# A change to a kernel

A Trainium2 kernel in Tile. Each change is traced through the code before it is run; then its result is given, and at the end why.

## The inputs

From the reference program:

~~~python
D_MODEL = 1024
BATCH = 1
SEQ = 1024
DEPTH = 1
N_META = 16
LEAD = 128
PAD = LEAD - N_META
EPS = 1e-6
GLA_HEADS = 4
GLA_DK = D_MODEL // 2
GLA_DV = D_MODEL
GLA_HK = GLA_DK // GLA_HEADS
GLA_HV = GLA_DV // GLA_HEADS
GLA_RANK = 16
GLA_NORMALIZER = 16.0
GLA_CHUNK = 64
SWA_HQ = 16
SWA_HKV = 2
SWA_HD = 64
SWA_GRP = SWA_HQ // SWA_HKV
SWA_WINDOW = 128
SWA_BLOCK = 128
SSD_DINNER = 2 * D_MODEL
SSD_HEADDIM = 64
SSD_HEADS = SSD_DINNER // SSD_HEADDIM
SSD_GROUPS = 4
SSD_HPG = SSD_HEADS // SSD_GROUPS
SSD_DSTATE = 128
SSD_CONV = 4
SSD_CHUNK = 128
SSD_XBC = SSD_DINNER + 2 * SSD_GROUPS * SSD_DSTATE
N_BRANCH = 3
D_FF = 4 * D_MODEL
IN_SIZES = (GLA_DK, GLA_DK, GLA_DV, GLA_DV, GLA_RANK,
            SWA_HQ * SWA_HD, SWA_HKV * SWA_HD, SWA_HKV * SWA_HD,
            SSD_DINNER, SSD_XBC, SSD_HEADS,
            N_BRANCH * D_MODEL)
N_IN = sum(IN_SIZES)
kernel_name = "hybrid_gla_swa_ssd_gated_merge"
_first_inputs = setup_inputs
~~~

The reference program's inputs, by name, type and shape:

~~~text
x: float32 [1, 1024, 1024]
meta_tokens: float32 [16, 1024]
norm_mix: float32 [1, 1024]
w_in: float32 [1, 1024, 12592]
b_gate: float32 [1, 3072]
gla_w_gate_up: float32 [1, 16, 512]
gla_b_gate_up: float32 [1, 512]
gla_norm: float32 [1, 256]
swa_sinks: float32 [1, 16]
ssd_conv_w: float32 [1, 4, 3072]
ssd_conv_b: float32 [1, 3072]
ssd_dt_bias: float32 [1, 32]
ssd_A_log: float32 [1, 32]
ssd_D: float32 [1, 32]
ssd_norm: float32 [1, 2048]
w_branch_gla: float32 [1, 1024, 1024]
w_branch_swa: float32 [1, 1024, 1024]
w_branch_ssd: float32 [1, 2048, 1024]
w_out: float32 [1, 1024, 1024]
norm_mlp: float32 [1, 1024]
w_mlp_in: float32 [1, 1024, 4096]
w_mlp_out: float32 [1, 4096, 1024]
final_norm: float32 [1024]
~~~

## The kernel

This version passes the check below. Parts that the changes do not touch are left out, as marked.

~~~python
from contextlib import ExitStack
import concourse.bass as bass
import concourse.tile as tile
from concourse import mybir
from concourse.masks import make_identity
from concourse._compat import with_exitstack
F32 = mybir.dt.float32
F32R = mybir.dt.float32r
U32 = mybir.dt.uint32
AF = mybir.ActivationFunctionType
ALU = mybir.AluOpType
PSUM = bass.MemoryType.PSUM
DRAM = bass.MemoryType.DRAM
P = 128
D = 1024
KD = D // P
SEQ = 1024
NM = 16
T = NM + SEQ
NT = SEQ // P
EPS = 1e-6
GQ, GK, GV, GR, GLR = 0, 512, 1024, 2048, 3072
SQ, SK, SV = 3088, 4112, 4240
MZ, MX, MDT, GATE = 4368, 6416, 9488, 9520
MB, MC = MX + 2048, MX + 2560
PIECES = ((0, 346), (346, 346), (692, 348))
CONV_PIECES = ((0, 346), (342, 350), (688, 352))
HALVES = ((NM, 512), (NM + 512, 512))
NEG = -1e38
ZA = 2
FG, FS, FE = (1, 1, 1, 0), (1, 1, 1, 0), (2, 1, 1, 1)
HP = 600
def up(ap, axis, shape):
    return ap.unsqueeze(axis).broadcast_to(shape)
@with_exitstack
def hybrid_layer_kernel(ctx, tc, x, meta_tokens, norm_mix, w_in, b_gate, gla_w_gate_up, gla_b_gate_up,
# ... lines 37 to 40 left out
    sub, add, mult, amax, amin = ALU.subtract, ALU.add, ALU.mult, ALU.max, ALU.min
# ... lines 42 to 45 left out
    const = ctx.enter_context(tc.tile_pool(name="const", bufs=1))
    wp = ctx.enter_context(tc.tile_pool(name="wp", bufs=2))
    dram = ctx.enter_context(tc.tile_pool(name="dram", bufs=1, space=DRAM))
    p1 = ctx.enter_context(ExitStack())
    acc = p1.enter_context(tc.tile_pool(name="acc", bufs=2, space=PSUM))
    sm = ctx.enter_context(tc.tile_pool(name="sm", bufs=4))
    def acc_tile():
        return acc.tile([P, 512], F32, tag="acc", name="acc_ps")
    def bank(pool, tag, bufs):
        return pool.tile([P, 512], F32, tag=tag, name=f"ps_{tag}", bufs=bufs)
    def bank_pool(name):
        return tc.tile_pool(name=name, bufs=1, space=PSUM, reuse_waits="tile")
    ident = const.tile([P, P], F32, name="ident")
    make_identity(nc, ident)
    mhalf = const.tile([P, 8], F32, name="mhalf")
    nc.gpsimd.memset(mhalf, -0.5)
    causal = const.tile([P, P], F32, name="causal")
# ... lines 63 to 66 left out
    def rstd_of(ss, n, name, rows=P, cols=1):
        ms = sm.tile([P, 8], F32, tag="ms", name="ms")
        nc.vector.tensor_scalar(ms[:rows, :cols], ss, 1.0 / n, EPS, op0=mult, op1=add)
        rs = sm.tile([P, 8], F32, tag="rs", name=name)
        nc.gpsimd.tensor_tensor(rs[:rows, :cols], ms[:rows, :cols], mhalf[:rows, :cols], ALU.pow)
        return rs[:rows, :cols]
    vec_src = ((norm_mix, 8), (norm_mlp, 8), (gla_norm, 2), (ssd_norm, 16), (b_gate, 24),
               (gla_b_gate_up, 4), (ssd_conv_b, 24))
    NV = sum(n for _, n in vec_src)
    vecs = const.tile([P, NV], F32, name="vecs")
    cw = const.tile([P, 4, 24], F32, name="cw")
    with tc.tile_pool(name="ld", bufs=1) as ld, bank_pool("bld") as bk:
        rows = ld.tile([P, P], F32, name="vrows")
        r0 = 0
        for src, n in vec_src:
            nc.scalar.dma_start(rows[r0:r0 + n, :], src[0].rearrange("(k p) -> k p", p=P))
            r0 += n
        ps = bank(bk, "a", 2)
        nc.tensor.transpose(out=ps[:, :NV], in_=rows[:NV, :], identity=ident[:NV, :NV])
        nc.vector.tensor_copy(vecs, ps[:, :NV])
        rows2 = ld.tile([P, P], F32, name="vrows2")
        nc.scalar.dma_start(rows2[:96, :], ssd_conv_w[0].rearrange("j (k p) -> (j k) p", p=P))
        ps = bank(bk, "a", 2)
# ... lines 90 to 93 left out
    for nm, (_, n) in zip(("nmix", "nmlp", "ngla", "nssd", "bgate", "bgk", "cb"), vec_src):
        offs[nm] = r0
        r0 += n
    def vec(nm, i):
        return vecs[:, offs[nm] + i:offs[nm] + i + 1]
    ogla = [dram.tile([2, P, SEQ], F32R, name=f"ogla{i}") for i in range(8)]
    oswa = dram.tile([2, D, SEQ], F32R, name="oswa")
    ossd = [dram.tile([2, P, SEQ], F32R, name=f"ossd{i}") for i in range(16)]
    gated = [dram.tile([P, SEQ], F32, name=f"gate{i}") for i in range(24)]
    zd = [dram.tile([SEQ, 512], F32, name=f"zd{i}") for i in range(4)]
    acs_d = dram.tile([32, SEQ], F32, name="acs_d")
    dec_d = dram.tile([32, NT], F32, name="dec_d")
    def w_split(loads, cols):
        raw = wp.tile([P, 2048], F32, tag="raw", name="w_raw")
        loads(raw)
        hi = wp.tile([P, 2048], F32R, tag="whi", name="w_hi")
        lo = wp.tile([P, 2048], F32R, tag="wlo", name="w_lo")
        nc.scalar.copy(hi[:, :cols], raw[:, :cols])
        nc.vector.tensor_tensor(lo[:, :cols], raw[:, :cols], hi[:, :cols].bitcast(F32), sub)
        return hi, lo
    def w_cols(view, ranges):
        tot = sum(n for _, n in ranges)
        def loads(raw):
            rv = raw[:, :KD * tot].rearrange("p (k c) -> p k c", k=KD)
            o = 0
            for c, n in ranges:
                nc.sync.dma_start(rv[:, :, o:o + n], view[:, :, c:c + n])
                o += n
        hi, lo = w_split(loads, KD * tot)
        return (hi[:, :KD * tot].rearrange("p (k c) -> p k c", k=KD),
                lo[:, :KD * tot].rearrange("p (k c) -> p k c", k=KD))
    def mm3(ps, pairs):
        n = len(pairs)
        for i, (lh, ll, rh, rl) in enumerate(pairs):
            nc.tensor.matmul(ps, lhsT=lh, rhs=rh, start=(i == 0), stop=False)
            nc.tensor.matmul(ps, lhsT=lh, rhs=rl, start=False, stop=False)
            nc.tensor.matmul(ps, lhsT=ll, rhs=rh, start=False, stop=(i == n - 1))
    def evac_split(hi, lo, ps, scale):
        nc.scalar.activation(hi, ps, AF.Copy, scale=scale)
        nc.vector.scalar_tensor_tensor(out=lo, in0=ps, scalar=scale, in1=hi.bitcast(F32), op0=mult, op1=sub)
    with p1:
        hp = p1.enter_context(tc.tile_pool(name="hp", bufs=1, side="right"))
        fp = p1.enter_context(tc.tile_pool(name="fp", bufs=2, side="right"))
        hh = [hp.tile([P, T], F32R, name=f"hh{k}") for k in range(KD)]
        hl = [hp.tile([P, T], F32R, name=f"hl{k}") for k in range(KD)]
        def fm(w, off, width, pieces, evac):
            whi, wlo = w
            for c0, n in pieces:
                ps = acc_tile()
                mm3(ps[:width, :n], [(whi[:, k, off:off + width], wlo[:, k, off:off + width],
                                      hh[k][:, c0:c0 + n], hl[k][:, c0:c0 + n]) for k in range(KD)])
                evac(ps[:width, :n], c0, n)
        def tm(w, off, width, c0, n):
            whi, wlo = w
            ps = acc_tile()
            o = ps[:n, :width]
            for k in range(KD):
                h_h, h_l = hh[k][:, c0:c0 + n], hl[k][:, c0:c0 + n]
                nc.tensor.matmul(o, lhsT=h_h, rhs=whi[:, k, off:off + width], start=(k == 0), stop=False)
                nc.tensor.matmul(o, lhsT=h_h, rhs=wlo[:, k, off:off + width], start=False, stop=False)
                nc.tensor.matmul(o, lhsT=h_l, rhs=whi[:, k, off:off + width], start=False, stop=(k == KD - 1))
            return o
        def zgen(g):
            for i in range(2):
                w = w_cols(w_in_v, ((MZ + g * 512 + i * 256, 256),))
                for t in range(NT):
                    st = fp.tile([P, 256], F32, tag="zs", name="zst")
                    nc.scalar.activation(st, tm(w, 0, 256, NM + t * P, P), AF.Silu)
                    nc.sync.dma_start(zd[g][t * P:(t + 1) * P, i * 256:(i + 1) * 256], st)
                    yield
        def ggen():
            for i in range(12):
                w = w_cols(w_in_v, ((GATE + i * 256, 256),))
                for j in range(2):
                    for piece in HALVES:
                        def ev(ps, c0, n, ct=2 * i + j):
                            st = fp.tile([P, 512], F32, tag="gs", name="gst")
                            nc.scalar.activation(st, ps, AF.Identity, bias=vec("bgate", ct))
                            nc.sync.dma_start(gated[ct][:, c0 - NM:c0 - NM + n], st)
                        fm(w, j * P, P, (piece,), ev)
                yield
        zfillers = [zgen(g) for g in range(4)]
        gfiller = ggen()
        def run(it, n):
            for _ in range(n):
                if next(it, 0) == 0:
                    return
        def zfill(n, g=0):
            run(zfillers[g], n)
        def fill(n):
            run(gfiller, n)
        with tc.tile_pool(name="n1", bufs=4) as n1, bank_pool("bn1") as bk:
            def norm_rows(src, rows, nm):
                xt = n1.tile([P, D], F32, tag="xt", name="xt")
                nc.sync.dma_start(xt[:rows], src)
                h = n1.tile([P, D], F32, tag="h", name="h", bufs=6)
                ss = sm.tile([P, 1], F32, tag="ss", name="ss")
                nc.scalar.activation(h[:rows], xt[:rows], AF.Square, accum_out=ss[:rows])
                rs = rstd_of(ss[:rows], D, "rs1", rows)
                nc.vector.tensor_scalar(h[:rows], xt[:rows], rs, None, op0=mult)
                return h
            def half(b):
                hs = [norm_rows(x2d[t * P:(t + 1) * P, :], P, t) for t in range(4 * b, 4 * b + 4)]
                c0, n = HALVES[b]
                for k in range(KD):
                    ps = bank(bk, "a", 6)
                    for t in range(4):
                        nc.tensor.transpose(out=ps[:, t * P:(t + 1) * P], in_=hs[t][:, k * P:(k + 1) * P],
                                            identity=ident)
                    evac_split(hh[k][:, c0:c0 + n], hl[k][:, c0:c0 + n], ps, vec("nmix", k))
# ... lines 204 to 206 left out
            for k in range(KD):
                ps = bank(bk, "a", 6)
                nc.tensor.transpose(out=ps[:, :NM], in_=hm[:NM, k * P:(k + 1) * P], identity=ident[:NM, :NM])
                evac_split(hh[k][:, :NM], hl[k][:, :NM], ps[:, :NM], vec("nmix", k))
            half(1)
            zfill(ZA)
        def gla():
            gc = es.enter_context(tc.tile_pool(name="gc", bufs=1, reuse_waits="tile"))
            gp = es.enter_context(tc.tile_pool(name="gp", bufs=1, reuse_waits="tile"))
            bk = es.enter_context(bank_pool("bgla"))
            wup = gc.tile([16, 512], F32, name="wup")
            nc.scalar.dma_start(wup, gla_w_gate_up[0])
            reset = gc.tile([P, T], F32, name="reset")
# ... lines 220 to 223 left out
            for i in range(3):
                a = gc.tile([P, P], F32, name=f"at{i}")
                nc.gpsimd.memset(a, 0.0)
                ats.append(a)
            for h in range(4):
                z = gp.tile([P, T], F32, tag="z", name="z")
                az = gp.tile([P, T], F32, tag="az", name="az")
# ... lines 231 to 239 left out
                G = gp.tile([P, T], F32, tag="G", name="G")
# ... lines 241 to 247 left out
                eg = gp.tile([P, SEQ], F32, tag="az", name="eg")
                nc.scalar.activation(eg, G[:, NM:], AF.Exp, scale=s16)
                kst = gp.tile([P, 8, 2, 64], F32, tag="kst", name="kst")
                kx = gp.tile([P, 8, 2, 64], F32, tag="kx", name="kx")
                ka = gp.tile([P, 8, 64], F32, tag="ka", name="ka")
                km = gp.tile([P, NM], F32, tag="km", name="km")
# ... lines 254 to 263 left out
                dab = gp.tile([P, 8], F32, tag="dab", name="dab")
# ... lines 265 to 267 left out
                vm = gp.tile([NM, 256], F32, tag="vm", name="vm")
                nc.scalar.copy(vm, tm(wv, 0, 256, 0, NM))
                for t in range(NT):
                    vtt = gp.tile([P, 256], F32, tag="vt", name="vt", bufs=8)
# ... lines 272 to 275 left out
                for t in range(NT):
                    rtt = gp.tile([P, 256], F32, tag="rt", name="rt", bufs=8)
# ... lines 278 to 280 left out
                kT = gp.tile([P, T], F32, tag="z", name="kT")
                def ek(ps, c0, n):
                    nc.scalar.copy(kT[:, c0:c0 + n], ps)
# ... lines 284 to 289 left out
                qd = gp.tile([P, SEQ], F32, tag="qd", name="qd")
                def eq(ps, c0, n):
                    nc.vector.scalar_tensor_tensor(out=qd[:, c0 - NM:c0 - NM + n], in0=ps, scalar=float(P) ** -0.5,
                                                   in1=eg[:, c0 - NM:c0 - NM + n], op0=mult, op1=mult)
                fm(wqk, P, P, HALVES, eq)
                qdr = qd.rearrange("p (a b t) -> p a b t", b=2, t=64)
                qx = gp.tile([P, 8, 2, 64], F32, tag="qx", name="qx")
                nc.gpsimd.tensor_copy(qx[:, :, 0, :], qdr[:, :, 0, :])
                nc.vector.tensor_tensor(qx[:, :, 1, :], qdr[:, :, 1, :], up(egr[:, :, 0, 63], 2, s8), mult)
                ktm = gp.tile([P, 8, P], F32, tag="ktm", name="ktm")
                for b in range(2):
                    ps = bank(bk, "tr", 2)
# ... lines 302 to 305 left out
                kmt = gp.tile([NM, P], F32, tag="kmt", name="kmt")
                ps = bank(bk, "tr", 2)
                nc.tensor.transpose(out=ps[:NM, :P], in_=km, identity=ident)
                nc.scalar.copy(kmt, ps[:NM, :P])
                fill(FG[h])
# ... lines 311 to 314 left out
                S = gp.tile([P, 256], F32, tag="S", name="S", bufs=2)
                nc.vector.tensor_copy(S, ps[:, :256])
                ogs = []
                for p in range(8):
# ... lines 319 to 331 left out
                    if p < 7:
                        psS = bank(bk, "S", 1)
                        nc.tensor.matmul(psS[:, :256], lhsT=ktm[:, p, :], rhs=vt[p], start=True, stop=True)
                        S2 = gp.tile([P, 256], F32, tag="S", name="S", bufs=2)
                        nc.vector.scalar_tensor_tensor(out=S2, in0=S, scalar=dab[:, p:p + 1], in1=psS[:, :256],
                                                       op0=mult, op1=add)
                        S = S2
                    og = gp.tile([P, 256], F32, tag="og", name="og", bufs=5)
                    ss = sm.tile([P, 1], F32, tag="ss", name="gss")
# ... lines 341 to 344 left out
                    if p % 4 == 3:
                        for c in range(2):
                            ps = bank(bk, "tr", 2)
# ... lines 348 to 350 left out
                            st = gp.tile([P, 2, 512], F32R, tag="st", name="gst", bufs=2)
# ... lines 352 to 355 left out
        def swa():
            sc = es.enter_context(tc.tile_pool(name="sc", bufs=1, reuse_waits="tile"))
            sp = es.enter_context(tc.tile_pool(name="sp", bufs=2, reuse_waits="tile"))
            bk = es.enter_context(bank_pool("bswa"))
            sinks = sc.tile([P, 16], F32, name="sinks")
            nc.scalar.dma_start(sinks, swa_sinks[0].partition_broadcast(P))
            m1 = sc.tile([P, 256], F32, name="m1")
            m0 = sc.tile([P, 144], F32, name="m0")
            nc.gpsimd.memset(m1, 0.0)
            nc.gpsimd.memset(m0, 0.0)
            def sel(ap, n, base, cm, step):
                nc.gpsimd.affine_select(out=ap, in_=ap, pattern=[[step, n]], compare_op=ALU.is_ge, fill=NEG,
                                        base=base, channel_multiplier=cm)
# ... lines 369 to 373 left out
            kT = sp.tile([P, T], F32, tag="pe", name="skT")
            vT = sp.tile([P, T], F32, tag="pe", name="svT")
# ... lines 376 to 378 left out
            for s in range(2):
                src, oth = slice(64 * s, 64 * s + 64), slice(64 - 64 * s, 128 - 64 * s)
                kh = sc.tile([P, T], F32R, name=f"kh{s}")
                kl = sc.tile([P, T], F32R, name=f"kl{s}")
# ... lines 383 to 387 left out
            vv = [sc.tile([P, NT, P], F32R, name=f"vv{s}") for s in range(2)]
            vvm = [sc.tile([NM, P], F32R, name=f"vvm{s}") for s in range(2)]
            def vsplit(dst, ps, s):
                nc.scalar.copy(dst[..., 0:64], ps[..., 64 * s:64 * s + 64])
                nc.vector.tensor_tensor(dst[..., 64:128], ps[..., 64 * s:64 * s + 64], dst[..., 0:64].bitcast(F32), sub)
# ... lines 393 to 404 left out
            for s in range(2):
                kh, kl = kk[s]
                for jg in range(2):
                    h0 = 8 * s + 4 * jg
                    w = w_cols(w_in_v, ((SQ + h0 * 64, 256),))
                    qq = [sp.tile([P, SEQ], F32R, tag="qq", name="qq", bufs=6) for _ in range(4)]
                    for j in range(2):
                        def ev(ps, c0, n, j=j):
                            c = slice(c0 - NM, c0 - NM + n)
                            q0, q1 = qq[2 * j][:, c], qq[2 * j + 1][:, c]
                            nc.scalar.activation(q0[0:64], ps[0:64], AF.Copy, scale=0.125)
                            nc.scalar.activation(q1[64:128], ps[64:128], AF.Copy, scale=0.125)
                            nc.vector.scalar_tensor_tensor(out=q0[64:128], in0=ps[0:64], scalar=0.125,
                                                           in1=q0[0:64].bitcast(F32), op0=mult, op1=sub)
                            nc.vector.scalar_tensor_tensor(out=q1[0:64], in0=ps[64:128], scalar=0.125,
                                                           in1=q1[64:128].bitcast(F32), op0=mult, op1=sub)
# ... lines 421 to 425 left out
        def swa_block(sp, bk, sinks, m0, m1, kh, kl, vv, vvm, qq, h0, b):
# ... lines 427 to 431 left out
            pe = sp.tile([P, 4, 256], F32, tag="pe", name="pe")
            mxs = sp.tile([P, 4], F32, tag="mxs", name="mxs")
            zs = sp.tile([P, 4], F32, tag="zs", name="zs")
# ... lines 435 to 445 left out
            es_ = sp.tile([P, 4], F32, tag="es", name="es")
# ... lines 447 to 453 left out
            nc.vector.reciprocal(zs, zs)
            nc.gpsimd.tensor_tensor(pe[:, :, :nk], pe[:, :, :nk], up(zs, 2, [P, 4, nk]), mult)
            pso = bank(bk, "o", 2)
            for ip, (k0, n, v) in enumerate(parts):
# ... lines 458 to 460 left out
                pT = sp.tile([P, 2, 512], F32R, tag="pT", name="pT", bufs=3)
# ... lines 462 to 466 left out
            t = sp.tile([64, 512], F32, tag="ot", name="ot")
            nc.scalar.copy(t, pso[64:128])
            nc.vector.tensor_tensor(t, pso[0:64], t, add)
            st = sp.tile([64, 2, 512], F32R, tag="st", name="sst", bufs=1)
# ... lines 471 to 476 left out
        def ssd(g):
            CH = 512
            zfill(1000, g)
            BF = ep.tile([P, T], F32, tag="BF", name="BF")
            CF = ep.tile([P, T], F32, tag="CF", name="CF")
            BT = ep.tile([P, NT + 1, P], F32, tag="BT", name="BT")
            xT = ep.tile([P, NT + 1, CH], F32, tag="xT", name="xT")
            def conv(w, off, ct, dst):
                def ev(ps, c0, n):
                    lead = 4 if c0 else 0
                    d0, m = c0 + lead, n - lead
                    nc.scalar.activation(dst[:, d0:d0 + m], ps[:, lead:], AF.Identity, scale=cw[:, 3, ct:ct + 1],
                                         bias=vec("cb", ct))
                    for j in range(2, -1, -1):
                        sh = 3 - j
                        o = 0 if lead else sh
                        d = dst[:, d0 + o:d0 + m]
                        nc.vector.scalar_tensor_tensor(out=d, in0=ps[:, lead + o - sh:n - sh], scalar=cw[:, j, ct:ct + 1],
                                                       in1=d, op0=mult, op1=add)
                    nc.scalar.activation(dst[:, d0:d0 + m], dst[:, d0:d0 + m], AF.Silu)
                fm(w, off, P, CONV_PIECES, ev)
            def to_tm(src, dst, c0):
                ps = bank(bk, "tr", 2)
                nc.tensor.transpose(out=ps[:NM, :P], in_=src[:, 0:NM], identity=ident)
                nc.vector.tensor_copy(dst[:NM, NT, c0:c0 + P], ps[:NM, :P])
                for b in range(2):
                    ps = bank(bk, "tr", 2)
                    for i in range(4):
                        t = 4 * b + i
                        nc.tensor.transpose(out=ps[:, i * P:(i + 1) * P], in_=src[:, NM + t * P:NM + (t + 1) * P],
                                            identity=ident)
                    nc.scalar.copy(dst[:, 4 * b:4 * b + 4, c0:c0 + P], ps.rearrange("p (a t) -> p a t", a=4))
            for i in range(2):
                w = w_cols(w_in_v, ((MX + g * CH + i * 256, 256),))
                for j in range(2):
                    xF = ep.tile([P, T], F32, tag="xF", name="xF", bufs=3)
                    conv(w, j * P, 4 * g + 2 * i + j, xF)
                    to_tm(xF, xT, (2 * i + j) * P)
            w = w_cols(w_in_v, ((MB + g * P, P), (MC + g * P, P)))
# ... lines 516 to 518 left out
            s3 = [P, 8, 64]
            def r3(ap):
                return ap.rearrange("p (h c) -> p h c", h=8)
            def tcol(t, a, rows=P):
                return up(tms[:rows, t, a * 32 + 8 * g:a * 32 + 8 * g + 8], 2, [rows, 8, 64])
            xe = ep.tile([P, CH], F32, tag="xe", name="xe", bufs=2)
            nc.vector.tensor_tensor(r3(xe[:NM]), r3(xT[:NM, NT, :]), tcol(NT, 3, NM), mult)
            ps = bank(bk, "y", 3)
            nc.tensor.matmul(ps, lhsT=BT[:NM, NT, :], rhs=xe[:NM], start=True, stop=True)
            S = ep.tile([P, CH], F32, tag="S", name="S", bufs=2)
            nc.vector.tensor_copy(S, ps)
            yns = []
            fill(FE[g])
            hpr = tc.high_priority(offset=HP)
            hpr.__enter__()
            for c in range(NT):
                cs = slice(NM + c * P, NM + (c + 1) * P)
                ab = ep.tile([P, 8, P], F32, tag="ab", name="ab", bufs=2)
                nc.gpsimd.dma_start(ab, acs_d[8 * g:8 * g + 8, c * P:(c + 1) * P].partition_broadcast(P))
                zt = ep.tile([P, CH], F32, tag="zt", name="zt", bufs=2)
                nc.gpsimd.dma_start(zt, zd[g][c * P:(c + 1) * P, :])
                psC = bank(bk, "cb", 1)
                nc.tensor.matmul(psC[:, :P], lhsT=BF[:, cs], rhs=CF[:, cs], start=True, stop=True)
                cb = ep.tile([P, P], F32, tag="cb", name="cb", bufs=2)
                nc.vector.tensor_tensor(cb, psC[:, :P], causal, mult)
                for h in range(8):
                    nc.vector.tensor_scalar(ab[:, h, :], ab[:, h, :], tms[:, c, 32 + 8 * g + h:32 + 8 * g + h + 1], 0.0,
                                            op0=sub, op1=amin)
                nc.scalar.activation(ab, ab, AF.Exp)
                nc.vector.tensor_tensor(ab, ab, up(cb, 1, [P, 8, P]), mult)
                xd = ep.tile([P, CH], F32, tag="xd", name="xd", bufs=2)
                nc.vector.tensor_tensor(r3(xd), r3(xT[:, c, :]), tcol(c, 0), mult)
                psD = bank(bk, "y", 3)
                for h in range(8):
                    nc.tensor.matmul(psD[:, h * 64:(h + 1) * 64], lhsT=ab[:, h, :], rhs=xd[:, h * 64:(h + 1) * 64],
                                     start=True, stop=True)
                psY = bank(bk, "y", 3)
                nc.tensor.matmul(psY, lhsT=CF[:, cs], rhs=S, start=True, stop=True)
                y = ep.tile([P, CH], F32, tag="y", name="y", bufs=2)
                nc.gpsimd.tensor_tensor(r3(y), r3(xT[:, c, :]), up(db[:, 8 * g:8 * g + 8], 2, s3), mult)
                t2 = ep.tile([P, CH], F32, tag="t2", name="t2", bufs=1)
                nc.vector.tensor_tensor(r3(t2), r3(psY), tcol(c, 2), mult)
                nc.vector.tensor_tensor(y, y, psD, add)
                nc.vector.tensor_tensor(y, y, t2, add)
                if c < NT - 1:
                    xe = ep.tile([P, CH], F32, tag="xe", name="xe", bufs=2)
                    nc.gpsimd.tensor_tensor(r3(xe), r3(xT[:, c, :]), tcol(c, 3), mult)
                    psS = bank(bk, "y", 3)
                    nc.tensor.matmul(psS, lhsT=BT[:, c, :], rhs=xe, start=True, stop=True)
                    S2 = ep.tile([P, CH], F32, tag="S", name="S", bufs=2)
                    nc.gpsimd.tensor_tensor(r3(S2), r3(S), up(decb[:, 8 * g:8 * g + 8, c], 2, s3), mult)
                    nc.vector.tensor_tensor(S2, S2, psS, add)
                    S = S2
                nc.vector.tensor_tensor(y, y, zt, mult)
                ss = sm.tile([P, 1], F32, tag="ss", name="yss")
                nc.scalar.activation(zt, y, AF.Square, accum_out=ss)
                rs = rstd_of(ss, CH, "yrs")
                yn = ep.tile([P, CH], F32, tag="yn", name="yn", bufs=2)
                nc.scalar.activation(yn, y, AF.Copy, scale=rs)
                yns.append(yn)
                if c % 2 == 1:
                    for i in range(4):
                        ps = bank(bk, "tr", 2)
                        for u in range(2):
                            nc.tensor.transpose(out=ps[:, u * P:(u + 1) * P],
                                                in_=yns[c - 1 + u][:, i * P:(i + 1) * P], identity=ident)
                        st = ep.tile([P, 2, 256], F32R, tag="st", name="yst", bufs=1)
                        evac_split(st[:, 0, :], st[:, 1, :], ps[:, :256], vec("nssd", 4 * g + i))
                        nc.sync.dma_start(ossd[4 * g + i].bitcast(F32).rearrange("s p t -> p s t")[:, :, (c - 1) * P:(c + 1) * P],
                                          st.bitcast(F32))
            hpr.__exit__(None, None, None)
        es = ExitStack()
        lrT = es.enter_context(tc.tile_pool(name="gl", bufs=1)).tile([16, T], F32, name="lrT")
        tms = hp.tile([P, NT + 1, P], F32, name="tms")
        with tc.tile_pool(name="dtp", bufs=1, reuse_waits="tile") as dp, bank_pool("bdt") as bk:
            def loads(raw):
                rv = raw[:, :KD * 64].rearrange("p (k c) -> p k c", k=KD)
                nc.gpsimd.memset(rv[:, :, 16:32], 0.0)
                nc.sync.dma_start(rv[:, :, 0:16], w_in_v[:, :, GLR:GLR + 16])
                nc.sync.dma_start(rv[:, :, 32:64], w_in_v[:, :, MDT:MDT + 32])
            hi, lo = w_split(loads, KD * 64)
            w = (hi[:, :KD * 64].rearrange("p (k c) -> p k c", k=KD), lo[:, :KD * 64].rearrange("p (k c) -> p k c", k=KD))
            dtb = dp.tile([64, 1], F32, name="dtb")
            nc.scalar.dma_start(dtb[32:64, :], ssd_dt_bias[0].unsqueeze(1))
            an = dp.tile([64, 1], F32, name="an")
# ... lines 604 to 607 left out
            e = dp.tile([64, T], F32, name="dte")
            dt = dp.tile([64, T], F32, name="dt")
            def ev(ps, c0, n):
                nc.scalar.copy(lrT[:, c0:c0 + n], ps[0:16])
                nc.scalar.activation(e[r, c0:c0 + n], ps[r], AF.Abs, bias=dtb[r])
                nc.vector.tensor_scalar(dt[r, c0:c0 + n], ps[r], dtb[r], 0.0, op0=add, op1=amax)
            fm(w, 0, 64, PIECES, ev)
            wv_ = dp.tile([64, T], F32, name="dtw")
            ln = dp.tile([64, T], F32, name="dtl")
# ... lines 617 to 625 left out
            stk = dp.tile([P, T], F32, name="stk")
            nc.vector.tensor_scalar(ln[r], dt[r], an[r], None, op0=mult)
            rst = dp.tile([64, T], F32, name="rst")
# ... lines 629 to 648 left out
        decb = hp.tile([P, 32, NT], F32, name="decb")
        nc.sync.dma_start(decb, dec_d.partition_broadcast(P))
        db = hp.tile([P, 32], F32, name="db")
# ... lines 652 to 656 left out
        with tc.tile_pool(name="ep", bufs=1, reuse_waits="tile") as ep, bank_pool("bssd") as bk:
# ... lines 658 to 660 left out
    with ExitStack() as p2:
        op = p2.enter_context(tc.tile_pool(name="op", bufs=24, reuse_waits="tile"))
        mp = p2.enter_context(tc.tile_pool(name="mp", bufs=8, reuse_waits="tile"))
        tp = p2.enter_context(tc.tile_pool(name="tp", bufs=2, reuse_waits="tile"))
        pp = p2.enter_context(tc.tile_pool(name="pp", bufs=8, space=PSUM, reuse_waits="tile"))
        def ps_tile():
            return pp.tile([P, 512], F32, tag="pp", name="pp_ps")
        def hl_tile():
            return op.tile([P, 2, 512], F32R, tag="o", name="o")
        merged = [mp.tile([P, SEQ], F32, tag="m", name=f"mg{i}") for i in range(8)]
        def mm6(ps, w, j, xs, k, n):
            for t, st, sp_ in ((0, True, False), (1, False, True)):
                lh = w[t][:, k, j * P:(j + 1) * P]
                for b in range(2):
                    nc.tensor.matmul(ps[b], lhsT=lh, rhs=xs[b][:, 0, :], start=(st and k == 0),
                                     stop=(sp_ and k == n - 1))
                    if t == 0:
                        nc.tensor.matmul(ps[b], lhsT=lh, rhs=xs[b][:, 1, :], start=False, stop=False)
        def branch(src, br, wv, first):
            o = []
            for k in range(KD):
                row = []
                for b in range(2):
                    t = hl_tile()
                    nc.gpsimd.dma_start(t, src[k].rearrange("s p t -> p s t")[:, :, b * 512:(b + 1) * 512])
                    row.append(t)
                o.append(row)
            for i in range(4):
                w = w_cols(wv, ((i * 256, 256),))
                pss = [[ps_tile() for _ in range(2)] for _ in range(2)]
                for k in range(KD):
                    for j in range(2):
                        mm6(pss[j], w, j, o[k], k, KD)
                for j in range(2):
                    ct = 2 * i + j
                    for b in range(2):
                        g = tp.tile([P, 512], F32, tag="g", name="g", bufs=4)
                        nc.sync.dma_start(g, gated[8 * br + ct][:, b * 512:(b + 1) * 512])
                        nc.scalar.activation(g, g, AF.Sigmoid)
                        m = merged[ct][:, b * 512:(b + 1) * 512]
                        if first:
                            nc.vector.tensor_tensor(m, pss[j][b], g, mult)
                        else:
                            nc.vector.tensor_tensor(g, pss[j][b], g, mult)
                            nc.gpsimd.tensor_tensor(m, m, g, add)
        def kview(w):
            return w.rearrange("(k p) c -> p k c", p=P)
        branch(ogla, 0, kview(w_branch_gla[0]), True)
        branch([oswa[:, k * P:(k + 1) * P, :] for k in range(KD)], 1, kview(w_branch_swa[0]), False)
        branch(ossd[0:8], 2, kview(w_branch_ssd[0][0:D]), False)
        branch(ossd[8:16], 2, kview(w_branch_ssd[0][D:2 * D]), False)
# ... lines 712 to 720 left out
        for t in range(NT):
            xt = mp.tile([P, D], F32, tag="m", name=f"x2_{t}")
            nc.sync.dma_start(xt, x2d[t * P:(t + 1) * P, :])
            x2.append(xt)
        fnb = tp.tile([P, D], F32, name="fnb", bufs=1)
        nc.sync.dma_start(fnb, final_norm.partition_broadcast(P))
        def tm2(ps, lhs, rhs):
            n = len(lhs)
            for i in range(n):
                x, (rh, rl) = lhs[i], rhs[i]
                nc.tensor.matmul(ps, lhsT=x[:, 0], rhs=rh, start=(i == 0), stop=False)
                nc.tensor.matmul(ps, lhsT=x[:, 0], rhs=rl, start=False, stop=False)
                nc.tensor.matmul(ps, lhsT=x[:, 1], rhs=rh, start=False, stop=(i == n - 1))
# ... lines 734 to 743 left out
        def row_rstd(t, sq):
            ss = sm.tile([P, 1], F32, tag="ss", name="ss2")
            nc.scalar.activation(sq, x2[t], AF.Square, accum_out=ss)
            return rstd_of(ss, D, "rs2")
        h2 = []
        for b in range(2):
            hs = []
            for t in range(4 * b, 4 * b + 4):
                h = tp.tile([P, D], F32, tag="h2", name="h2", bufs=4)
# ... lines 753 to 763 left out
        NB = 16
        for blk in range(NB):
            w = w_cols(wmi_v, ((blk * 256, 256),))
            hid = []
            for j in range(2):
                for b in range(2):
# ... lines 770 to 772 left out
                    rl = tp.tile([P, 512], F32, tag="g", name="rl", bufs=4)
# ... lines 774 to 778 left out
                    hid.append(t)
            def loads(raw, blk=blk):
                nc.sync.dma_start(raw.rearrange("p (k c) -> p k c", k=2), kview(w_mlp_out[0][blk * 256:(blk + 1) * 256, :]))
            wo = w_split(loads, 2048)
            for t in range(NT):
# ... lines 784 to 791 left out
                if blk == NB - 1:
                    y = tp.tile([P, D], F32, tag="h2", name="yout", bufs=4)
# ... lines 794 to 796 left out
_INS = ['x', 'meta_tokens', 'norm_mix', 'w_in', 'b_gate', 'gla_w_gate_up', 'gla_b_gate_up', 'gla_norm',
# ... lines 798 to 800 left out
_OUTS = [((1, 1024, 1024), 'float32')]
def kernel(**inputs):
# ... lines 803 to 809 left out
    for name in _INS:
        a = _np.ascontiguousarray(inputs[name])
        arrays[f"in_{name}_dram"] = a
        args.append(nc.dram_tensor(f"in_{name}_dram", a.shape, _mybir.dt.from_np(a.dtype), kind="ExternalInput").ap())
    for i, (shape, dtype) in enumerate(_OUTS):
        dt = _mybir.dt.from_np(_np.dtype(dtype))
        args.append(nc.dram_tensor(f"out_{i}_dram", shape, dt, kind="ExternalOutput").ap())
# ... lines 817 to 822 left out
~~~

## The check

Each version is built for the chip and then run in the instruction-level simulator with its race detector on. The run must end, and the outputs must be finite and agree with the reference within bounds. A version can fail by a data race, a semaphore race, a deadlock, NaN or inf, wrong values, a read of memory that it has not written, or a refusal by the build. The simulator fills memory that was never written with NaN and refuses most reads of bytes that still belong to an earlier tile. Tile gives a tile its slot at its first write; tiles of one tag take their slots in the order in which the code first writes them, while other ready work may be reordered; a deadlock over slots is found when the kernel is built. The race detector takes semaphore waits and drains, with what follows from them, as order. Queue order serves between TensorE's matmuls and transposes, except in the row-tile case below; on another engine it does not order a compute instruction's write after an earlier compute instruction's read, whatever the distance. It also counts as data races, when nothing orders them, two engines on one PSUM bank and 32-partition quadrant, reads included; two matmuls from different row tiles of one tiling mode into one bank and quadrant; and two Pool instructions in which different Q7 cores both read or both write the same 16 partitions, the cores being counted from each operand's start partition. A wait on an engine's compute instruction covers its earlier compute instructions. Most reads of SBUF or PSUM bytes last written under another tensor's name are refused, padding included.

## Change 1, to the kernel above

~~~diff
--- before.py
+++ after.py
@@ -28,7 +28,7 @@
 HALVES = ((NM, 512), (NM + 512, 512))
 NEG = -1e38
 ZA = 2
-FG, FS, FE = (1, 1, 1, 0), (1, 1, 1, 0), (2, 1, 1, 1)
+FG, FS, FE = (1, 1, 1, 0), (1, 0, 1, 1), (1, 1, 1, 1)
 HP = 600
 def up(ap, axis, shape):
     return ap.unsqueeze(axis).broadcast_to(shape)
@@ -47,7 +47,7 @@
     wp = ctx.enter_context(tc.tile_pool(name="wp", bufs=2))
     dram = ctx.enter_context(tc.tile_pool(name="dram", bufs=1, space=DRAM))
     p1 = ctx.enter_context(ExitStack())
-    acc = p1.enter_context(tc.tile_pool(name="acc", bufs=2, space=PSUM))
+    acc = p1.enter_context(tc.tile_pool(name="acc", bufs=3, space=PSUM))
     sm = ctx.enter_context(tc.tile_pool(name="sm", bufs=4))
     def acc_tile():
         return acc.tile([P, 512], F32, tag="acc", name="acc_ps")
@@ -98,20 +98,30 @@
         return vecs[:, offs[nm] + i:offs[nm] + i + 1]
     ogla = [dram.tile([2, P, SEQ], F32R, name=f"ogla{i}") for i in range(8)]
     oswa = dram.tile([2, D, SEQ], F32R, name="oswa")
-    ossd = [dram.tile([2, P, SEQ], F32R, name=f"ossd{i}") for i in range(16)]
+    ossd = [dram.tile([2, 512, SEQ], F32R, name=f"ossd{g}") for g in range(4)]
     gated = [dram.tile([P, SEQ], F32, name=f"gate{i}") for i in range(24)]
     zd = [dram.tile([SEQ, 512], F32, name=f"zd{i}") for i in range(4)]
     acs_d = dram.tile([32, SEQ], F32, name="acs_d")
     dec_d = dram.tile([32, NT], F32, name="dec_d")
-    def w_split(loads, cols):
+    def w_split(loads, cols, scales=None):
         raw = wp.tile([P, 2048], F32, tag="raw", name="w_raw")
         loads(raw)
         hi = wp.tile([P, 2048], F32R, tag="whi", name="w_hi")
         lo = wp.tile([P, 2048], F32R, tag="wlo", name="w_lo")
-        nc.scalar.copy(hi[:, :cols], raw[:, :cols])
-        nc.vector.tensor_tensor(lo[:, :cols], raw[:, :cols], hi[:, :cols].bitcast(F32), sub)
+        if scales is not None:
+            n = cols // len(scales)
+            for i, sc in enumerate(scales):
+                c = slice(i * n, (i + 1) * n)
+                nc.scalar.activation(hi[:, c], raw[:, c], AF.Copy, scale=sc)
+                nc.vector.scalar_tensor_tensor(out=lo[:, c], in0=raw[:, c], scalar=sc, in1=hi[:, c].bitcast(F32),
+                                               op0=mult, op1=sub)
+            return hi, lo
+        h = cols // 2
+        for c in (slice(0, h), slice(h, cols)):
+            nc.scalar.copy(hi[:, c], raw[:, c])
+            nc.vector.tensor_tensor(lo[:, c], raw[:, c], hi[:, c].bitcast(F32), sub)
         return hi, lo
-    def w_cols(view, ranges):
+    def w_cols(view, ranges, scales=None):
         tot = sum(n for _, n in ranges)
         def loads(raw):
             rv = raw[:, :KD * tot].rearrange("p (k c) -> p k c", k=KD)
@@ -119,7 +129,7 @@
             for c, n in ranges:
                 nc.sync.dma_start(rv[:, :, o:o + n], view[:, :, c:c + n])
                 o += n
-        hi, lo = w_split(loads, KD * tot)
+        hi, lo = w_split(loads, KD * tot, scales)
         return (hi[:, :KD * tot].rearrange("p (k c) -> p k c", k=KD),
                 lo[:, :KD * tot].rearrange("p (k c) -> p k c", k=KD))
     def mm3(ps, pairs):
@@ -196,7 +206,7 @@
                 hs = [norm_rows(x2d[t * P:(t + 1) * P, :], P, t) for t in range(4 * b, 4 * b + 4)]
                 c0, n = HALVES[b]
                 for k in range(KD):
-                    ps = bank(bk, "a", 6)
+                    ps = bank(bk, "a", 5)
                     for t in range(4):
                         nc.tensor.transpose(out=ps[:, t * P:(t + 1) * P], in_=hs[t][:, k * P:(k + 1) * P],
                                             identity=ident)
@@ -205,7 +215,7 @@
             half(0)
             zfill(4)
             for k in range(KD):
-                ps = bank(bk, "a", 6)
+                ps = bank(bk, "a", 5)
                 nc.tensor.transpose(out=ps[:, :NM], in_=hm[:NM, k * P:(k + 1) * P], identity=ident[:NM, :NM])
                 evac_split(hh[k][:, :NM], hl[k][:, :NM], ps[:, :NM], vec("nmix", k))
             half(1)
@@ -298,13 +308,13 @@
                 nc.vector.tensor_tensor(qx[:, :, 1, :], qdr[:, :, 1, :], up(egr[:, :, 0, 63], 2, s8), mult)
                 ktm = gp.tile([P, 8, P], F32, tag="ktm", name="ktm")
                 for b in range(2):
-                    ps = bank(bk, "tr", 2)
+                    ps = bank(bk, "tr", 1)
                     for i in range(4):
                         nc.tensor.transpose(out=ps[:, i * P:(i + 1) * P],
                                             in_=kst[:, 4 * b + i].rearrange("p b t -> p (b t)"), identity=ident)
                     nc.scalar.copy(ktm[:, 4 * b:4 * b + 4, :].rearrange("p a t -> p (a t)"), ps)
                 kmt = gp.tile([NM, P], F32, tag="kmt", name="kmt")
-                ps = bank(bk, "tr", 2)
+                ps = bank(bk, "tr", 1)
                 nc.tensor.transpose(out=ps[:NM, :P], in_=km, identity=ident)
                 nc.scalar.copy(kmt, ps[:NM, :P])
                 fill(FG[h])
@@ -344,7 +354,7 @@
                     ogs.append(og)
                     if p % 4 == 3:
                         for c in range(2):
-                            ps = bank(bk, "tr", 2)
+                            ps = bank(bk, "tr", 1)
                             for i in range(4):
                                 nc.tensor.transpose(out=ps[:, i * P:(i + 1) * P],
                                                     in_=ogs[p - 3 + i][:, c * P:(c + 1) * P], identity=ident)
@@ -453,7 +463,7 @@
             nc.vector.tensor_tensor(zs, zs, es_, add)
             nc.vector.reciprocal(zs, zs)
             nc.gpsimd.tensor_tensor(pe[:, :, :nk], pe[:, :, :nk], up(zs, 2, [P, 4, nk]), mult)
-            pso = bank(bk, "o", 2)
+            pso = bank(bk, "o", 1)
             for ip, (k0, n, v) in enumerate(parts):
                 pst = bank(bk, "tr", 2)
                 for j in range(4):
@@ -509,7 +519,7 @@
             for i in range(2):
                 w = w_cols(w_in_v, ((MX + g * CH + i * 256, 256),))
                 for j in range(2):
-                    xF = ep.tile([P, T], F32, tag="xF", name="xF", bufs=3)
+                    xF = ep.tile([P, T], F32, tag="xF", name="xF", bufs=2)
                     conv(w, j * P, 4 * g + 2 * i + j, xF)
                     to_tm(xF, xT, (2 * i + j) * P)
             w = w_cols(w_in_v, ((MB + g * P, P), (MC + g * P, P)))
@@ -521,72 +531,69 @@
                 return ap.rearrange("p (h c) -> p h c", h=8)
             def tcol(t, a, rows=P):
                 return up(tms[:rows, t, a * 32 + 8 * g:a * 32 + 8 * g + 8], 2, [rows, 8, 64])
+            cb = ep.tile([P, NT, P], F32, tag="cb", name="cb")
+            for b in range(2):
+                ps = bank(bk, "tr", 2)
+                for i in range(4):
+                    cs = slice(NM + (4 * b + i) * P, NM + (4 * b + i + 1) * P)
+                    nc.tensor.matmul(ps[:, i * P:(i + 1) * P], lhsT=BF[:, cs], rhs=CF[:, cs], start=True, stop=True)
+                nc.vector.tensor_tensor(cb[:, 4 * b:4 * b + 4, :], ps.rearrange("p (a t) -> p a t", a=4),
+                                        up(causal, 1, [P, 4, P]), mult)
             xe = ep.tile([P, CH], F32, tag="xe", name="xe", bufs=2)
             nc.vector.tensor_tensor(r3(xe[:NM]), r3(xT[:NM, NT, :]), tcol(NT, 3, NM), mult)
             ps = bank(bk, "y", 3)
             nc.tensor.matmul(ps, lhsT=BT[:NM, NT, :], rhs=xe[:NM], start=True, stop=True)
             S = ep.tile([P, CH], F32, tag="S", name="S", bufs=2)
             nc.vector.tensor_copy(S, ps)
-            yns = []
             fill(FE[g])
-            hpr = tc.high_priority(offset=HP)
-            hpr.__enter__()
-            for c in range(NT):
-                cs = slice(NM + c * P, NM + (c + 1) * P)
-                ab = ep.tile([P, 8, P], F32, tag="ab", name="ab", bufs=2)
-                nc.gpsimd.dma_start(ab, acs_d[8 * g:8 * g + 8, c * P:(c + 1) * P].partition_broadcast(P))
-                zt = ep.tile([P, CH], F32, tag="zt", name="zt", bufs=2)
-                nc.gpsimd.dma_start(zt, zd[g][c * P:(c + 1) * P, :])
-                psC = bank(bk, "cb", 1)
-                nc.tensor.matmul(psC[:, :P], lhsT=BF[:, cs], rhs=CF[:, cs], start=True, stop=True)
-                cb = ep.tile([P, P], F32, tag="cb", name="cb", bufs=2)
-                nc.vector.tensor_tensor(cb, psC[:, :P], causal, mult)
-                for h in range(8):
-                    nc.vector.tensor_scalar(ab[:, h, :], ab[:, h, :], tms[:, c, 32 + 8 * g + h:32 + 8 * g + h + 1], 0.0,
-                                            op0=sub, op1=amin)
-                nc.scalar.activation(ab, ab, AF.Exp)
-                nc.vector.tensor_tensor(ab, ab, up(cb, 1, [P, 8, P]), mult)
-                xd = ep.tile([P, CH], F32, tag="xd", name="xd", bufs=2)
-                nc.vector.tensor_tensor(r3(xd), r3(xT[:, c, :]), tcol(c, 0), mult)
-                psD = bank(bk, "y", 3)
-                for h in range(8):
-                    nc.tensor.matmul(psD[:, h * 64:(h + 1) * 64], lhsT=ab[:, h, :], rhs=xd[:, h * 64:(h + 1) * 64],
-                                     start=True, stop=True)
-                psY = bank(bk, "y", 3)
-                nc.tensor.matmul(psY, lhsT=CF[:, cs], rhs=S, start=True, stop=True)
-                y = ep.tile([P, CH], F32, tag="y", name="y", bufs=2)
-                nc.gpsimd.tensor_tensor(r3(y), r3(xT[:, c, :]), up(db[:, 8 * g:8 * g + 8], 2, s3), mult)
-                t2 = ep.tile([P, CH], F32, tag="t2", name="t2", bufs=1)
-                nc.vector.tensor_tensor(r3(t2), r3(psY), tcol(c, 2), mult)
-                nc.vector.tensor_tensor(y, y, psD, add)
-                nc.vector.tensor_tensor(y, y, t2, add)
-                if c < NT - 1:
-                    xe = ep.tile([P, CH], F32, tag="xe", name="xe", bufs=2)
-                    nc.gpsimd.tensor_tensor(r3(xe), r3(xT[:, c, :]), tcol(c, 3), mult)
-                    psS = bank(bk, "y", 3)
-                    nc.tensor.matmul(psS, lhsT=BT[:, c, :], rhs=xe, start=True, stop=True)
-                    S2 = ep.tile([P, CH], F32, tag="S", name="S", bufs=2)
-                    nc.gpsimd.tensor_tensor(r3(S2), r3(S), up(decb[:, 8 * g:8 * g + 8, c], 2, s3), mult)
-                    nc.vector.tensor_tensor(S2, S2, psS, add)
-                    S = S2
-                nc.vector.tensor_tensor(y, y, zt, mult)
-                ss = sm.tile([P, 1], F32, tag="ss", name="yss")
-                nc.scalar.activation(zt, y, AF.Square, accum_out=ss)
-                rs = rstd_of(ss, CH, "yrs")
-                yn = ep.tile([P, CH], F32, tag="yn", name="yn", bufs=2)
-                nc.scalar.activation(yn, y, AF.Copy, scale=rs)
-                yns.append(yn)
-                if c % 2 == 1:
+            with tc.high_priority(offset=HP):
+                for c in range(NT):
+                    cs = slice(NM + c * P, NM + (c + 1) * P)
+                    ab = ep.tile([P, 8, P], F32, tag="ab", name="ab", bufs=2)
+                    nc.sync.dma_start(ab, acs_d[8 * g:8 * g + 8, c * P:(c + 1) * P].partition_broadcast(P))
+                    zt = ep.tile([P, CH], F32, tag="zt", name="zt", bufs=2)
+                    nc.sync.dma_start(zt, zd[g][c * P:(c + 1) * P, :])
+                    nc.gpsimd.tensor_tensor(ab, ab, up(tms[:, c, 32 + 8 * g:40 + 8 * g], 2, [P, 8, P]), sub)
+                    nc.vector.tensor_scalar(ab, ab, 0.0, None, op0=amin)
+                    nc.scalar.activation(ab, ab, AF.Exp)
+                    nc.vector.tensor_tensor(ab, ab, up(cb[:, c, :], 1, [P, 8, P]), mult)
+                    xd = ep.tile([P, CH], F32, tag="xd", name="xd", bufs=2)
+                    nc.vector.tensor_tensor(r3(xd), r3(xT[:, c, :]), tcol(c, 0), mult)
+                    psD = bank(bk, "y", 3)
+                    for h in range(8):
+                        nc.tensor.matmul(psD[:, h * 64:(h + 1) * 64], lhsT=ab[:, h, :], rhs=xd[:, h * 64:(h + 1) * 64],
+                                         start=True, stop=True)
+                    psY = bank(bk, "y", 3)
+                    nc.tensor.matmul(psY, lhsT=CF[:, cs], rhs=S, start=True, stop=True)
+                    y = ep.tile([P, CH], F32, tag="y", name="y", bufs=2)
+                    nc.gpsimd.tensor_tensor(r3(y), r3(xT[:, c, :]), up(db[:, 8 * g:8 * g + 8], 2, s3), mult)
+                    t2 = ep.tile([P, CH], F32, tag="t2", name="t2", bufs=1)
+                    nc.vector.tensor_tensor(r3(t2), r3(psY), tcol(c, 2), mult)
+                    nc.vector.tensor_tensor(y, y, psD, add)
+                    nc.vector.tensor_tensor(y, y, t2, add)
+                    if c < NT - 1:
+                        xe = ep.tile([P, CH], F32, tag="xe", name="xe", bufs=2)
+                        nc.gpsimd.tensor_tensor(r3(xe), r3(xT[:, c, :]), tcol(c, 3), mult)
+                        psS = bank(bk, "y", 3)
+                        nc.tensor.matmul(psS, lhsT=BT[:, c, :], rhs=xe, start=True, stop=True)
+                        S2 = ep.tile([P, CH], F32, tag="S", name="S", bufs=2)
+                        nc.gpsimd.tensor_tensor(r3(S2), r3(S), up(decb[:, 8 * g:8 * g + 8, c], 2, s3), mult)
+                        nc.vector.tensor_tensor(S2, S2, psS, add)
+                        S = S2
+                    nc.vector.tensor_tensor(y, y, zt, mult)
+                    ss = sm.tile([P, 1], F32, tag="ss", name="yss")
+                    nc.scalar.activation(zt, y, AF.Square, accum_out=ss)
+                    rs = rstd_of(ss, CH, "yrs")
+                    nc.scalar.activation(y, y, AF.Copy, scale=rs)
+                    ps = bank(bk, "tr", 2)
                     for i in range(4):
-                        ps = bank(bk, "tr", 2)
-                        for u in range(2):
-                            nc.tensor.transpose(out=ps[:, u * P:(u + 1) * P],
-                                                in_=yns[c - 1 + u][:, i * P:(i + 1) * P], identity=ident)
-                        st = ep.tile([P, 2, 256], F32R, tag="st", name="yst", bufs=1)
-                        evac_split(st[:, 0, :], st[:, 1, :], ps[:, :256], vec("nssd", 4 * g + i))
-                        nc.sync.dma_start(ossd[4 * g + i].bitcast(F32).rearrange("s p t -> p s t")[:, :, (c - 1) * P:(c + 1) * P],
-                                          st.bitcast(F32))
-            hpr.__exit__(None, None, None)
+                        nc.tensor.transpose(out=ps[:, i * P:(i + 1) * P], in_=y[:, i * P:(i + 1) * P], identity=ident)
+                    st = ep.tile([P, 2, CH], F32R, tag="st", name="yst", bufs=2)
+                    nc.scalar.copy(st[:, 0, :], ps)
+                    nc.vector.tensor_tensor(st[:, 1, :], ps, st[:, 0, :].bitcast(F32), sub)
+                    for u in range(2):
+                        nc.sync.dma_start(ossd[g].bitcast(F32)[u].rearrange("(i p) t -> p i t", p=P)[:, :, c * P:(c + 1) * P],
+                                          st[:, u, :].bitcast(F32).rearrange("p (i t) -> p i t", i=4))
         es = ExitStack()
         lrT = es.enter_context(tc.tile_pool(name="gl", bufs=1)).tile([16, T], F32, name="lrT")
         tms = hp.tile([P, NT + 1, P], F32, name="tms")
@@ -676,7 +683,7 @@
                                      stop=(sp_ and k == n - 1))
                     if t == 0:
                         nc.tensor.matmul(ps[b], lhsT=lh, rhs=xs[b][:, 1, :], start=False, stop=False)
-        def branch(src, br, wv, first):
+        def branch(src, br, wv, first, scales=None):
             o = []
             for k in range(KD):
                 row = []
@@ -686,7 +693,7 @@
                     row.append(t)
                 o.append(row)
             for i in range(4):
-                w = w_cols(wv, ((i * 256, 256),))
+                w = w_cols(wv, ((i * 256, 256),), scales)
                 pss = [[ps_tile() for _ in range(2)] for _ in range(2)]
                 for k in range(KD):
                     for j in range(2):
@@ -707,8 +714,9 @@
             return w.rearrange("(k p) c -> p k c", p=P)
         branch(ogla, 0, kview(w_branch_gla[0]), True)
         branch([oswa[:, k * P:(k + 1) * P, :] for k in range(KD)], 1, kview(w_branch_swa[0]), False)
-        branch(ossd[0:8], 2, kview(w_branch_ssd[0][0:D]), False)
-        branch(ossd[8:16], 2, kview(w_branch_ssd[0][D:2 * D]), False)
+        for q in range(2):
+            branch([ossd[2 * q + k // 4][:, (k % 4) * P:(k % 4 + 1) * P, :] for k in range(KD)], 2,
+                   kview(w_branch_ssd[0][q * D:(q + 1) * D]), False, [vec("nssd", 8 * q + k) for k in range(KD)])
         mh = []
         for b in range(2):
             for k in range(KD):
~~~

### Trace

1. Hunks in order.
   - `FG, FS, FE`: filler counts.
   - `acc`: PSUM bufs 2 to 3.
   - `ossd`: 16 DRAM tiles become 4 of [2, 512, SEQ]. `w_split` gains `scales`, and its plain path works in two halves. `w_cols` passes `scales` on.
   - `bn1` tag "a": 6 to 5. `bgla` tag "tr": 2 to 1, three places. `bswa` tag "o": 2 to 1.
   - `xF`: bufs 3 to 2.
   - SSD: `cb` is made once as [P, 8, P] through "tr" banks and bank tag "cb" goes. The `ab` and `zt` loads move to `nc.sync`, the subtraction to Pool and the minimum to one DVE op. `yn` goes, `y` is scaled in place, transposes run per chunk, and `st` becomes [P, 2, 512] with bufs 2 and no nssd scale.
   - `branch` takes `scales`; the ssd calls index the new `ossd` and pass nssd.

2. PSUM has 8 banks. During `bn1`: 3 + 5 = 8. In `ssd` the old sum is acc 2 + tr 2 + y 3 + cb 1 = 8; the new one is 3 + 2 + 3 = 8. In `bgla` acc gains one and tr loses one, so the sum stays; in `bswa` acc gains one and "o" loses one. `bld` holds 2 beside acc's 3. `bdt`'s tags are left out, as are some of gla's and swa's. Phase two opens `pp` with 8 banks after `with p1` has closed. Every printed sum fits.

3. Does a ring of one bank deadlock? In gla, b = 0 fills "tr" with four transposes and `nc.scalar.copy(ktm...)` drains it; b = 1 takes the bank; then `kmt` takes it and `nc.scalar.copy(kmt, ps[:NM, :P])` drains it. At p = 3 and p = 7, c = 0 is emptied by the left-out evacuation before c = 1. In swa, `pso` is read by `nc.scalar.copy(t, pso[64:128])` and by the add into `t`; neither needs the next block's `pso`. No holder waits on a later writer of its own tag, so a ring of one only serialises.

4. Filler counts. `ggen` has 12 steps. Old explicit counts are FG 3 + FS 3 + FE 5 = 11; new ones are 3 + 3 + 4 = 10. Could gate tiles 22 and 23, or 20 and 21, stay unwritten? The passing code already needed at least one more step from a left-out line (FS's use and the end of the ssd block are left out). A draining call such as the printed `zfill(1000, g)` absorbs any count; a fixed single step would leave `gated` short by two tiles. The printed lines do not decide it, and no fault can be based on them.

5. SBUF in the ssd phase, in bytes per partition.
   - wp: 3 × 2 × 8192 = 49152.
   - hp: 16 × 4160 + 4608 + 1024 + 128 = 72320.
   - fp: 2 × 1024 + 2 × 2048 = 6144.
   - ep: BF 4160, CF 4160, BT 4608, xT 18432, xF 8320, xe 4096, S 4096, cb 4096, ab 8192, zt 4096, xd 4096, y 4096, t2 2048, st 8192; total 82688.
   - const: 512 + 32 + 512 + 352 + 384 = 1792; sm with 32-byte slots: 384.

   Sum: 212480. The Trainium skill's SBUF page gives 224 KiB less 16 KiB, about 208 KiB = 212992. The margin is a few hundred bytes before left-out tiles. The change itself adds cb 3072 + st 6144 − xF 4160 − yn 4096 = 960. `lrT` (4160) would not have fitted in the old total of 211520 either, so its stack must be closed by then. The sum fits on the printed lines, narrowly.

6. `w_split` plain path. For cols = 2048, h = 1024, with slices 0:1024 and 1024:2048. For the dt weights cols = 512, h = 256. Both halves of `hi` and `lo` are written, and `raw` is fully loaded before: the memset plus two DMAs cover 0:16, 16:32 and 32:64. Nothing is unwritten.

7. Scaled path. `len(scales)` is 8, n = 256, and slice i is exactly k = i of the "(k c)" layout. `activation(..., AF.Copy, scale=sc)` takes a [P, 1] fp32 operand, a per-partition pointer that the ScalarE page allows. `lo` = raw·sc − hi with a [P, 1] scalar on DVE, all in SBUF from partition 0. `vecs` lives in `const`, so it is still alive in phase two.

8. Does nssd meet the right channel? For q = 0, k = 5: tile `ossd[1]`, rows 128:256, channel block 4·1 + 1 = 5; scale vec 5, weight rows 5·128. For q = 1, k = 7: `ossd[3]`, rows 384:512, block 15; scale 8 + 7 = 15, weight rows D + 7·128. The scale depends on the contraction row alone, so moving it from activation to weight leaves the product unchanged up to rounding. The hi/lo pair keeps the precision on both sides.

9. `cb`. b = 0 takes chunks 0 to 3, columns 16:144 up to 400:528; b = 1 ends at 912:1040 = T. Four matmuls with `start=True` share one bank. The PSUM page warns that a second first_mm clears bits of open groups; here each column group is one matmul with start and stop, and the data stay. The mask multiply has one PSUM input, shape [P, 4, P], with `up(causal, 1, ...)`. `cb[:, c, :]` is read only after its half is written. With one slot, group g+1's write waits for g's last read at c = 7, which does not depend on g+1.

10. `ab`. Pool computes ab[p, h, t] − tms[p, c, 32+8g+h], shape [P, 8, P]; for g = 3 the columns are 56:64. This equals the eight old scalar subtractions, and the DVE minimum with 0.0 follows. The operands are SBUF and start at partition 0, so each Pool core stays in its own 16 partitions. DVE, ScalarE and Pool touch `ab` in place, and Tile supplies those semaphores. The DMAs on SP copy fp32 to fp32, so no cast bars HWDGE.

11. Output tail. `zt` is overwritten by Square after `y*zt`; `y` is scaled by `rs` in place after Square has read it; then four transposes fill one "tr" bank completely. `st[:, 0, :]` gets the copy and `st[:, 1, :]` the remainder, so all 1024 elements are written. ScalarE and DVE read the same bank, which collides if simultaneous; Tile serialises same-bank pairs of two engines within a tensor, and the operand `st[:, 0, :].bitcast(F32)` also orders DVE after the copy.

12. Store. For u, the destination [512, 1024] viewed as p i t gives [128, 4, 128] at columns c·128; the source "p (i t)" has the same shape, its partition in dim 0. Row i·128 + p matches transpose block i. For c = 0 to 7 all 1024 columns are written, for u = 0 and 1. The reader takes [2, 128, SEQ] slices as "s p t -> p s t", the form `oswa` uses, with F32R at both ends. DRAM is covered completely.

13. Could SP's in-order queue lock between stores of chunk c and loads of chunk c+2? The load waits for the slots of chunk c, whose readers do not need that chunk's store; the store needs compute whose loads precede it. `y`, S and `xe` keep two slots as before, and "y" banks keep the order psD, psY, psS. No cycle is seen.

14. Weighing. No printed line holds a fault. The riskiest new access is phase two's read of the regrouped `ossd` with nssd moved into the weights, closed by `[vec("nssd", 8 * q + k) for k in range(KD)]` matching `ossd[2 * q + k // 4]`. What remains open is the narrow SBUF margin and the left-out end of the gate filler. The forecast is a pass.

Verdict before the run: it passes the check (chance of passing: 83 in 100).

### Result

The version passed the check.

## Why change 1 passed

A near version produced NaN or inf:

~~~text
NonfiniteError: dt.float32@ab_8647_set:[[1024, 128], [1, 1024]]_acted has 15578 nonfinite elements, 11.88507080078125%
~~~

From that version to this one:

~~~diff
--- before.py
+++ after.py
@@ -555,7 +555,7 @@
                     nc.sync.dma_start(zt, zd[g][c * P:(c + 1) * P, :])
                     nc.gpsimd.tensor_tensor(ab, ab, up(tms[:, c, 32 + 8 * g:40 + 8 * g], 2, [P, 8, P]), sub)
+                    nc.vector.tensor_scalar(ab, ab, 0.0, None, op0=amin)
                     nc.scalar.activation(ab, ab, AF.Exp)
-                    nc.vector.scalar_tensor_tensor(out=ab, in0=ab, scalar=1.0, in1=up(cb[:, c, :], 1, [P, 8, P]),
-                                                   op0=amin, op1=mult)
+                    nc.vector.tensor_tensor(ab, ab, up(cb[:, c, :], 1, [P, 8, P]), mult)
                     xd = ep.tile([P, CH], F32, tag="xd", name="xd", bufs=2)
                     nc.vector.tensor_tensor(r3(xd), r3(xT[:, c, :]), tcol(c, 0), mult)
~~~

The easiest place to break was the exponent. `ab` holds differences of `acs_d` rows and `tms` columns for all 128 × 128 pairs, both sides of the causal mask. On the masked side the difference is likely positive and large, which is what would make Exp overflow; the code that forms the sums is left out, so its size is not shown. The kept line is `nc.vector.tensor_scalar(ab, ab, 0.0, None, op0=amin)`, before `nc.scalar.activation(ab, ab, AF.Exp)`: every exponent is at most 0, so every result is at most 1. The earlier kernel had the same guard in `op0=sub, op1=amin`.

The near version took the exponential unclamped and applied `op0=amin` with 1.0 afterwards. Its message names `ab`, `_acted`, 15578 nonfinite of 128 × 1024 = 131072 elements, which is 11.885%. That the writer is the Exp is likely: it is the activation on `ab`. The deciding rule comes from the message and the stated check: a nonfinite value on the way fails, even if a later minimum with 1.0 and a zero of `cb` would have hidden it. Whether the chip would then give correct outputs is not run.

The moved scale also holds: `vec("nssd", 8 * q + k)` matches `ossd[2 * q + k // 4]` row for row.

The trace in hindsight. Step 10 touches the deciding line, "the DVE minimum with 0.0 follows", and matches it to the old form, but never asks what it prevents: overflow in Exp on masked pairs. Step 14 ranked the regrouped `ossd` as riskiest instead, and steps 8 and 12 close that soundly.

Recounted: step 5 gives 49152 + 72320 + 6144 + 82688 + 1792 + 384 = 212480, a few hundred bytes below about 208 KiB, and growth 3072 + 6144 − 4160 − 4096 = 960; step 4 gives 11 and 10 of 12.

Steps 2, 3, 4 and 5 rested partly on left-out lines. The pass settles that the gate filler is drained, that SBUF fits and that one-bank rings do not deadlock in the build.

To carry over. When a clamp on a masked decay matrix is moved or merged, check that it still stands before the exponential, because this check refuses an infinity there even if a later minimum and mask remove it.
